# A change to a kernel

A Trainium2 kernel in raw Bass. Each change is traced through the code before it is run; then its result is given, and at the end why.

## The inputs

From the reference program:

~~~python
D_MODEL = 1024
BATCH = 1
SEQ = 256
DEPTH = 1
DEC_BATCH = 1
DEC_SEQ = 2048
PAST_LEN = 512
GRID_W = 64
H_RET = 4
HD_RET = 128
W_RET = H_RET * HD_RET
H_ML = 4
HD_ML = 128
W_ML = H_ML * HD_ML
MIX_W = W_RET + W_ML
N_DIR = 2
IN_COLS = 4 * W_RET + 4 * W_ML + 2 * N_DIR * H_ML
D_FF = 4 * D_MODEL
CHUNK = 128
CONV_W = 3
EPS = 1e-6
ROPE_BASE = 10000.0
F32 = jnp.float32
kernel_name = 'bidir_retention_mlstm_hybrid_dit_step'
_drawn_inputs = setup_inputs
def setup_inputs(seed: int = 0) -> dict:
    key = jax.random.key(seed)
    ks = jax.random.split(key, 26)
    def nrm(k, shape, s):
        return jax.random.normal(k, shape, F32) * s
    hidx = jnp.arange(H_RET, dtype=F32)
    gam = 1.0 - 2.0 ** (-5.0 - hidx)
    base_logit = jnp.log(gam) - jnp.log1p(-gam)
    f_bias = jnp.linspace(3.0, 6.0, H_ML, dtype=F32)
    i_b = nrm(ks[16], (DEPTH, N_DIR, 1, H_ML), 0.1)
    f_b = f_bias + nrm(ks[17], (DEPTH, N_DIR, 1, H_ML), 0.1)
    return {
        'x_prompt': nrm(ks[0], (BATCH, SEQ, D_MODEL), 1.0),
        'x_sample': nrm(ks[1], (DEC_BATCH, DEC_SEQ, D_MODEL), 1.0),
        'state_ret': nrm(ks[2], (DEC_BATCH, DEPTH, N_DIR, H_RET, HD_RET, HD_RET), 0.5),
        'state_mlstm_C': nrm(ks[3], (DEC_BATCH, DEPTH, N_DIR, H_ML, HD_ML, HD_ML), 0.5),
        'state_mlstm_n': nrm(ks[4], (DEC_BATCH, DEPTH, N_DIR, H_ML, HD_ML), 0.5),
        'state_mlstm_m': nrm(ks[5], (DEC_BATCH, DEPTH, N_DIR, H_ML), 0.5),
        'c': nrm(ks[6], (DEC_BATCH, D_MODEL), 1.0),
        'c_ctx': nrm(ks[7], (D_MODEL,), 1.0),
        'w_ada': nrm(ks[8], (DEPTH, D_MODEL, 6 * D_MODEL), 0.5 * D_MODEL ** -0.5),
        'b_ada': nrm(ks[9], (DEPTH, 6 * D_MODEL), 0.1),
        'norm1_g': 1.0 + nrm(ks[10], (DEPTH, D_MODEL), 0.05),
        'norm2_g': 1.0 + nrm(ks[11], (DEPTH, D_MODEL), 0.05),
        'w_in': nrm(ks[12], (DEPTH, D_MODEL, IN_COLS), D_MODEL ** -0.5),
        'conv_w': nrm(ks[13], (DEPTH, CONV_W, 2 * W_ML), CONV_W ** -0.5),
        'ret_decay_logit': base_logit + nrm(ks[14], (DEPTH, N_DIR, H_RET), 0.1),
        'mlstm_gate_bias': jnp.concatenate([i_b, f_b], axis=2),
        'ret_gn_g': 1.0 + nrm(ks[18], (DEPTH, W_RET), 0.05),
        'mlstm_gn_g': 1.0 + nrm(ks[19], (DEPTH, W_ML), 0.05),
        'w_out': nrm(ks[20], (DEPTH, MIX_W, D_MODEL), MIX_W ** -0.5),
        'w_ff1': nrm(ks[21], (DEPTH, D_MODEL, D_FF), D_MODEL ** -0.5),
        'w_ff2': nrm(ks[22], (DEPTH, D_FF, D_MODEL), D_FF ** -0.5),
        'final_g': 1.0 + nrm(ks[23], (D_MODEL,), 0.05),
    }
def setup_inputs(seed=0):
    import zlib
    import numpy as np
    out = dict(_drawn_inputs(seed))
    spreads = {}
    factors = {'state_ret': 4.597,
     'state_mlstm_C': 4.732,
     'state_mlstm_n': 8.0,
     'state_mlstm_m': 8.0,
     'ret_gn_g': 8.0,
     'mlstm_gn_g': 8.0,
     'norm2_g': 4.447}
    for name, (base, spread) in spreads.items():
        noise = np.random.default_rng([zlib.crc32(name.encode()), seed]).standard_normal(out[name].shape)
        drawn = base * np.exp(spread * noise) if base else spread * noise
        out[name] = __import__('jax').numpy.asarray(drawn.astype(out[name].dtype))
    for name, factor in factors.items():
        out[name] = (out[name] * factor).astype(out[name].dtype)
    return out
~~~

## The kernel

This version passes the check below. Parts that the changes do not touch are left out, as marked.

~~~python
from contextlib import ExitStack
import concourse.bass as bass
from concourse import mybir
# ... lines 4 to 9 stand in the diff
KT = D // P
HEADS = 4
HD = 128
W = HEADS * HD
AUG = HD + 1
CTX = 256
LAT = 2048
CTX_TILES = CTX // P
TILES = (CTX + LAT) // P
PAIRS = TILES // 2
TOKENS = CTX + LAT
FF = 4 * D
FF_CHUNKS = FF // P
BLK = 512
MOD = 6 * D
EPS = 1e-6
# ... lines 26 to 28 left out
ROWS = 8
FAR = 1e30
def over_tiles(engine, body):
    for j in range(2):
        body(0, j, 0)
    with engine.Fori(1, PAIRS) as pair:
        for j in range(2):
# ... lines 36 to 43 stand in the diff
            "mqk": dram("mqk_rows", [TOKENS + 4, 2 * W]),
            "mqk2": dram("conv_rows", [TOKENS, 2 * W]),
            "gate": dram("gate_rows_out", [TOKENS, D]),
            "rows": dram("scalar_rows", [5 * ROWS, TOKENS]),
            "mdec": dram("backward_decays", [TILES, HEADS]),
# ... lines 49 to 55 stand in the diff
            def sb(name, shape):
                return c2.enter_context(nc.sbuf_tensor(name, shape, F32))
            keep = {
                "ident": ident,
                "grows": sb("grows", [P, TOKENS]),
                "mret": sb("mret", [P, HEADS, P]),
                "qdec": sb("qdec", [P, 2, HEADS, P]),
# ... lines 63 to 67 left out
            gate_rows(nc, a, s, keep, out)
            backward_scan(nc, a, s, keep, out)
            forward_scan(nc, a, s, keep, out)
        keep = {"ident": ident}
        output(nc, a, s, keep)
        mlp(nc, a, s, keep, out)
class Scope:
# ... lines 75 to 82 stand in the diff
        self.sems.append(self.nc.alloc_semaphore(name=f"{self.name}_{name}"))
        return self.sems[-1]
# ... lines 85 to 90 stand in the diff
    with ExitStack() as ctx:
        m = Scope(nc, ctx, "mod")
        cond = m.sb("cond", [P, 2, KT])
        sig = m.sb("sig", [P, 2, KT])
        act_c = m.sb("act", [P, 2, KT])
        w = m.sb("w", [P, RING, KT, BLK])
        bias = m.sb("bias", [2, RING, BLK])
        row = m.sb("row", [2, 2, BLK])
        acc = m.ps("acc", [P, 2, BLK])
        cond_loaded, sig_done, silu_done = m.sem("cond_loaded"), m.sem("sig_done"), m.sem("silu_done")
        w_loaded = [m.sem(f"w_loaded{j}") for j in range(RING)]
        product, row_ready = m.sem("product"), m.sem("row_ready")
        row_stored = [m.sem(f"row_stored{j}") for j in range(2)]
        ident_loaded = m.sem("ident_loaded")
        w_ada = a["w_ada"][0].rearrange("(p k) n -> p k n", k=KT)
        block = ctx.enter_context(nc.Block())
# ... lines 107 to 113 left out
        def _(sp):
            sp.dma_start(cond[:, 0, :], a["c_ctx"].rearrange("(p k) -> p k", k=KT)).then_inc(cond_loaded, 16)
            sp.dma_start(cond[:, 1, :], a["c"][0].rearrange("(p k) -> p k", k=KT)).then_inc(cond_loaded, 16)
            sp.dma_start(keep["ident"][:, :], a["ident"]).then_inc(ident_loaded, 16)
            def load(r, j):
                n = r * RING + j
                if not (isinstance(r, int) and r == 0):
                    sp.wait_ge(row_ready, n - RING + 1)
                sp.dma_start(w[:, j, :, :], w_ada[:, :, bass.ts(n, BLK)]).then_inc(w_loaded[j], 16)
                sp.dma_start(bias[:, j, :], a["b_ada"][0:1, bass.ts(n, BLK)].to_broadcast([2, BLK])
                             ).then_inc(w_loaded[j], 16)
            over_blocks(sp, load)
            sp.wait_ge(ident_loaded, 16)
        @block.scalar
        def _(act):
            act.wait_ge(cond_loaded, 32)
            act.activation(sig[:, :, :], cond[:, :, :], ACT.Sigmoid).then_inc(sig_done, 1)
        @block.tensor
        def _(pe):
            pe.wait_ge(silu_done, 1)
            def multiply(r, j):
                n = r * RING + j
                pe.wait_ge(w_loaded[j], 32 * (r + 1))
                if not (isinstance(r, int) and n < 2):
                    pe.wait_ge(row_ready, n - 1)
                for k in range(KT):
                    last = pe.matmul(acc[0:2, j % 2, :], act_c[:, :, k], w[:, j, k, :], start=(k == 0), stop=(k == KT - 1))
                last.then_inc(product, 1)
            over_blocks(pe, multiply)
        @block.vector
        def _(dve):
            dve.wait_ge(sig_done, 1)
            dve.tensor_tensor(act_c[:, :, :], cond[:, :, :], sig[:, :, :], ALU.mult).then_inc(silu_done, 1)
            def add_bias(r, j):
                n = r * RING + j
                dve.wait_ge(product, n + 1)
                if not (isinstance(r, int) and n < 2):
                    dve.wait_ge(row_stored[j % 2], 16 * (2 * r + j // 2))
                dve.tensor_tensor(row[:, j % 2, :], acc[0:2, j % 2, :], bias[:, j, :], ALU.add).then_inc(row_ready, 1)
            over_blocks(dve, add_bias)
        @block.gpsimd
        def _(pool):
            def store(r, j):
                n = r * RING + j
                pool.wait_ge(row_ready, n + 1)
                pool.dma_start(s["mod"][:, bass.ts(n, BLK)], row[:, j % 2, :]).then_inc(row_stored[j % 2], 16)
            over_blocks(pool, store)
            for j in range(2):
                pool.wait_ge(row_stored[j], 16 * NB // 2)
# ... lines 163 to 167 left out
def projection(nc, a, s, keep):
    NB = 8
    ident = keep["ident"]
    with ExitStack() as ctx:
# ... lines 172 to 177 left out
        hT = m.sb("hT", [P, 2, KT, P])
# ... lines 179 to 183 left out
        scale = m.sb("scale", [P, D])
        rope = m.sb("rope", [P, 2, 2, HD // 2])
        turn = m.sb("turn", [P, 2, HEADS, HD // 2])
        junk = m.sb("junk", [P, D])
        ssq = m.sb("ssq", [P, 2])
        mean = m.sb("mean", [P, 2])
        rstd = m.sb("rstd", [P, 2])
        power = m.sb("power", [P, 1])
        zrow = m.sb("zrow", [4, 2 * W])
        acc = m.ps("acc", [P, 4, BLK])
        tps = m.ps("tps", [P, KT, P])
        gps = m.ps("gps", [P, BLK])
        w_loaded = [m.sem(f"w_loaded{n}") for n in range(NB)]
        wg_loaded, gb_loaded = m.sem("wg_loaded"), m.sem("gb_loaded")
        gb_zero, wg_zero, wg_ready = m.sem("gb_zero"), m.sem("wg_zero"), m.sem("wg_ready")
        mod_loaded, gnorm_loaded = m.sem("mod_loaded"), m.sem("gnorm_loaded")
        scale_ready = m.sem("scale_ready")
        x_loaded = [m.sem(f"x_loaded{j}") for j in range(2)]
        ssq_ready, mean_ready, rstd_ready = m.sem("ssq_ready"), m.sem("mean_ready"), m.sem("rstd_ready")
        scaled, h_ready = m.sem("scaled"), m.sem("h_ready")
        transposed, hT_ready = m.sem("transposed"), m.sem("hT_ready")
        product, gate_product = m.sem("product"), m.sem("gate_product")
# ... lines 206 to 212 left out
        power_ready = m.sem("power_ready")
        block = ctx.enter_context(nc.Block())
# ... lines 215 to 218 left out
            def load(pair, j, seq):
                t = 2 * pair + j
                if seq == 1:
                    sp.wait_ge(transposed, t - 1)
                src = a["x_sample"][0, bass.ts(t - CTX_TILES, P), :] if seq else a["x_prompt"][0, bass.ts(t, P), :]
                sp.dma_start(x[:, j, :], src).then_inc(x_loaded[j], 16)
                if seq:
                    sp.wait_ge(staged[1], t - 1)
                    sp.dma_start(rope[:, j, :, :], a["rope"][bass.ts(t - CTX_TILES, P), :, :]).then_inc(x_loaded[j], 16)
# ... lines 228 to 423 left out
def gate_rows(nc, a, s, keep, out):
    G = 64
# ... lines 426 to 435 left out
        final = m.sb("final", [G, 4, TILES, P])
# ... lines 437 to 449 left out
        block = ctx.enter_context(nc.Block())
# ... lines 451 to 459 left out
        def _(sp):
            sp.dma_start(logit[:, :], a["ret_decay_logit"].rearrange("o d h -> o (d h)").to_broadcast([P, 8])
                         ).then_inc(loaded, 16)
            sp.dma_start(shapes[:, :, :], a["shapes"]).then_inc(loaded, 16)
            sp.dma_start(cols[:, :], a["cols"]).then_inc(loaded, 16)
            sp.wait_ge(m_zero, 1)
            for d in range(2):
                sp.dma_start(m_in[32 * d:32 * d + 4, CTX_TILES:CTX_TILES + 1],
                             a["state_mlstm_m"][0, 0, d, :].rearrange("(h o) -> h o", o=1)).then_inc(m_loaded, 16)
# ... lines 469 to 562 left out
        def _(pool):
            pool.memset(m_in[:, :], 0.0).then_inc(m_zero, 1)
            pool.wait_ge(dve_step, DV_FINAL + 3 + 5)
            for kind, src in ((U, ping), (EN, pong), (WE, cum_b), (MX, logi), (WI, logf)):
                for d in range(2):
                    at = kind * ROWS + 4 * d
                    pool.dma_start(s["rows"][at:at + 4, :], src[32 * d:32 * d + 4, :, :].rearrange("p c t -> p (c t)")
                                   ).then_inc(stored, 16)
            for d in range(2):
                pool.dma_start(out["m"][0, 0, d, :].rearrange("(h o) -> h o", o=1), m_ctx[32 * d:32 * d + 4, :]
                               ).then_inc(stored, 16)
            pool.dma_start(s["mdec"].rearrange("c (h o) -> h c o", o=1), logf[32:36, :, 0:1], allow_slow_non_contiguous=True
                           ).then_inc(stored, 16)
            pool.wait_ge(stored, 13 * 16)
# ... lines 577 to 594 left out
        at = slice(W + h * AUG, W + (h + 1) * AUG)
        last = dve.scalar_tensor_tensor(out=new[:, at], in0=old[:, at], scalar=mdec(h),
                                        in1=kv_ml(h), op0=ALU.mult, op1=ALU.add)
# ... lines 598 to 626 left out
        block = ctx.enter_context(nc.Block())
# ... lines 628 to 660 left out
        def _(act):
            def silu(pair, j, seq):
                r = 2 * pair + j
                act.wait_ge(conv_sum, r + 1)
                if seq:
                    act.wait_ge(q_ready, r - 1)
                act.activation(sig[:, j, :], xs[:, j, 1, :], ACT.Sigmoid).then_inc(sig_ready, 1)
            over_tiles(act, silu)
# ... lines 669 to 754 left out
def forward_scan(nc, a, s, keep, out):
    ident = keep["ident"]
    with ExitStack() as ctx:
# ... lines 758 to 780 left out
        mean = m.sb("mean", [P, 8])
        var = m.sb("var", [P, 8])
        rstd = m.sb("rstd", [P, 8])
        power = m.sb("power", [P, 8])
# ... lines 785 to 802 left out
        squared, normed, y_ready = m.sem("squared"), m.sem("normed"), m.sem("y_ready")
        y_stored = [m.sem(f"y_stored{j}") for j in range(2)]
        zeroed, cached, ctx_stored = m.sem("zeroed"), m.sem("cached"), m.sem("ctx_stored")
        power_ready = m.sem("power_ready")
        block = ctx.enter_context(nc.Block())
# ... lines 808 to 867 left out
        def _(pe):
            def chunk_step(pair, j, seq):
# ... lines 870 to 896 left out
                for d in range(2):
                    for h in range(HEADS):
                        at = slice(W + h * AUG, W + (h + 1) * AUG)
                        pe.matmul(num(d, h), aml[:, d, h, :], v1[:, j, h, :], start=True, stop=False)
                        last = pe.matmul(num(d, h), mlq(d, h), (state if d == 0 else bst)[:, j, at],
# ... lines 902 to 905 left out
                for h in range(HEADS):
                    at = slice(h * HD, (h + 1) * HD)
                    pe.matmul(sc[:, 0, at], kret[:, at], qkv[:, j, 2, at], start=True, stop=True)
                for h in range(HEADS):
                    last = pe.matmul(kvm(h), kml[:, h * HD:(h + 1) * HD], v1[:, j, h, :], start=True, stop=True)
# ... lines 911 to 913 left out
        def _(dve):
# ... lines 915 to 917 left out
            def chunk_step(pair, j, seq):
# ... lines 919 to 924 left out
                for d in range(2):
                    for h in range(HEADS):
                        last = dve.scalar_tensor_tensor(out=wts[:, d, h, :], in0=wide[:, j, 0, 4 * d + h, :],
# ... lines 928 to 941 left out
                for d in range(2):
                    last = dve.tensor_tensor(aml[:, d, :, :], sc[:, 1, :].rearrange("p (h t) -> p h t", h=HEADS),
# ... lines 944 to 957 left out
                for d, dst in ((0, o[:, HEADS:2 * HEADS, :]), (1, hb[:, :, :])):
                    last = dve.tensor_tensor(dst.rearrange("p (b g) e -> p b g e", g=2), head_sum(d),
# ... lines 960 to 963 left out
                dve.tensor_tensor(o[:, HEADS:2 * HEADS, :], o[:, HEADS:2 * HEADS, :], hb[:, :, :], ALU.add).then_inc(o_ready, 1)
# ... lines 965 to 972 left out
                dve.tensor_reduce(mean[:, :], o[:, :, :], AX_X, ALU.add).then_inc(norm_step, 1)
                dve.wait_ge(norm_step, 5 * c + 1)
                dve.tensor_scalar(mean[:, :], mean[:, :], 1.0 / HD, None, ALU.mult).then_inc(norm_step, 1)
                dve.wait_ge(norm_step, 5 * c + 2)
                wide_mean = mean[:, :].rearrange("p (h o) -> p h o", o=1).to_broadcast([P, 2 * HEADS, HD])
                dve.tensor_tensor(o[:, :, :], o[:, :, :], wide_mean, ALU.subtract).then_inc(centred, 1)
                dve.wait_ge(squared, c + 1)
                dve.wait_ge(centred, c + 1)
                dve.tensor_reduce(var[:, :], y[:, j, :].rearrange("p (h e) -> p h e", e=HD), AX_X, ALU.add).then_inc(norm_step, 1)
                dve.wait_ge(norm_step, 5 * c + 3)
                dve.tensor_scalar(var[:, :], var[:, :], 1.0 / HD, EPS, ALU.mult, ALU.add).then_inc(norm_step, 1)
                dve.wait_ge(norm_step, 5 * c + 5)
                wide_std = rstd[:, :].rearrange("p (h o) -> p h o", o=1).to_broadcast([P, 2 * HEADS, HD])
                dve.tensor_tensor(y[:, j, :].rearrange("p (h e) -> p h e", e=HD), o[:, :, :], wide_std, ALU.mult).then_inc(normed, 1)
                dve.wait_ge(normed, c + 1)
                dve.tensor_tensor(y[:, j, :], y[:, j, :], gate[:, j, :], ALU.mult).then_inc(y_ready, 1)
            over_tiles(dve, chunk_step)
        @block.gpsimd
        def _(pool):
            for j in range(2):
                last = pool.memset(v1[:, j, :, HD:AUG], 1.0)
            last.then_inc(ones_ready, 1)
            pool.memset(power[:, :], -0.5).then_inc(power_ready, 1)
            pool.wait_ge(power_ready, 1)
            def chunk_step(pair, j, seq):
# ... lines 998 to 1000 left out
                pool.tensor_tensor(kret[:, :].rearrange("p (h e) -> p h e", h=HEADS),
                                   qkv[:, j, 1, :].rearrange("p (h e) -> p h e", h=HEADS),
                                   keep["kdec"][:, 0:4].rearrange("p (h o) -> p h o", o=1).to_broadcast([P, HEADS, HD]),
                                   ALU.mult).then_inc(kret_ready, 1)
                pool.wait_ge(cols_ready, c + 1)
                pool.tensor_tensor(kml[:, :].rearrange("p (h e) -> p h e", h=HEADS),
                                   qk[:, j, W:2 * W].rearrange("p (h e) -> p h e", h=HEADS),
                                   cols[:, WE, 0:4].rearrange("p (h o) -> p h o", o=1).to_broadcast([P, HEADS, HD]),
                                   ALU.mult).then_inc(kml_ready, 1)
                pool.wait_ge(norm_step, 5 * c + 4)
                pool.tensor_tensor(rstd[:, :], var[:, :], power[:, :], ALU.pow).then_inc(norm_step, 1)
                pool.wait_ge(y_ready, c + 1)
                pool.dma_start(s["y"][bass.ts(c, P), :], y[:, j, :]).then_inc(y_stored[j], 16)
            over_tiles(pool, chunk_step)
            for j in range(2):
                pool.wait_ge(y_stored[j], 16 * PAIRS)
def output(nc, a, s, keep):
# ... lines 1018 to 1030 stand in the diff
        gain = m.sb("gain", [P, D])
        junk = m.sb("junk", [P, D])
        ssq = m.sb("ssq", [P, 2])
        rstd = m.sb("rstd", [P, 2])
        mean = m.sb("mean", [P, 2])
        power = m.sb("power", [P, 1])
# ... lines 1037 to 1045 stand in the diff
        x1_stored = [m.sem(f"x1_stored{j}") for j in range(2)]
        hT_stored = [m.sem(f"hT_stored{j}") for j in range(2)]
        power_ready = m.sem("power_ready")
        block = ctx.enter_context(nc.Block())
        @block.sync
        def _(sp):
            def load(pair, j, seq):
                t = 2 * pair + j
                if seq:
                    sp.wait_ge(x1_ready, t - 1)
                sp.dma_start(y[:, j, :], s["y"][bass.ts(t, P), :]).then_inc(loaded[j], 16)
                src = a["x_sample"][0, bass.ts(t - CTX_TILES, P), :] if seq else a["x_prompt"][0, bass.ts(t, P), :]
                sp.dma_start(x[:, j, :], src).then_inc(loaded[j], 16)
            for j in range(2):
# ... lines 1060 to 1066 stand in the diff
                                 ).then_inc(mod_loaded, 16)
            sp.dma_start(gain[:, :], a["norm2_g"].to_broadcast([P, D])).then_inc(mod_loaded, 16)
            with sp.Fori(1, PAIRS) as pair:
                for j in range(2):
                    load(pair, j, 1)
        @block.scalar
        def _(act):
            def tile_step(pair, j, seq):
# ... lines 1075 to 1117 stand in the diff
                                         op0=ALU.add, op1=ALU.mult).then_inc(scale_ready, 1)
# ... lines 1119 to 1125 stand in the diff
                dve.tensor_tensor(x1[:, j, :], acc[:, j, :, :].rearrange("p n c -> p (n c)"), g1[:, seq, :], ALU.mult
                                  ).then_inc(gated, 1)
                dve.wait_ge(gated, t + 1)
                dve.wait_ge(loaded[j], 32 * (pair + 1))
                dve.tensor_tensor(x1[:, j, :], x1[:, j, :], x[:, j, :], ALU.add).then_inc(x1_ready, 1)
                dve.wait_ge(ssq_ready, t + 1)
                dve.tensor_scalar(mean[:, j:j + 1], ssq[:, j:j + 1], 1.0 / D, EPS, ALU.mult, ALU.add).then_inc(rstd_step, 1)
                dve.wait_ge(rstd_step, 2 * t + 2)
                if seq:
                    dve.wait_ge(h_T, t - 1)
                dve.scalar_tensor_tensor(out=h[:, j, :], in0=x1[:, j, :], scalar=rstd[:, j:j + 1], in1=scale[:, seq, :],
# ... lines 1137 to 1142 stand in the diff
            pool.memset(power[:, :], -0.5).then_inc(power_ready, 1)
            pool.wait_ge(power_ready, 1)
            def store(pair, j, seq):
                t = 2 * pair + j
                pool.wait_ge(x1_ready, t + 1)
# ... lines 1148 to 1325 stand in the diff
        "b_ada", "norm1_g", "norm2_g", "w_in", "conv_w", "ret_decay_logit", "mlstm_gate_bias", "ret_gn_g", "mlstm_gn_g",
        "w_out", "w_ff1", "w_ff2", "final_g"]
_OUTS = [("y_p", (1, 256, 1024)), ("y_s", (1, 2048, 1024)), ("ret", (1, 1, 2, 4, 128, 128)), ("C", (1, 1, 2, 4, 128, 128)),
         ("n", (1, 1, 2, 4, 128)), ("m", (1, 1, 2, 4))]
def shape_constants():
    import numpy as np
    i = np.arange(128, dtype=np.float32)
# ... lines 1333 to 1337 left out
    rows = np.arange(2048, dtype=np.float32) // 64
    grid_cols = np.arange(2048, dtype=np.float32) % 64
    inv = (10000.0 ** (-np.arange(32, dtype=np.float64) / 32)).astype(np.float32)
# ... lines 1341 to 1359 left out
~~~

## The check

Each version is built for the chip and then run in the instruction-level simulator with its race detector on. The run must end, and the outputs must be finite and agree with the reference within bounds. A version can fail by a data race, a semaphore race, a deadlock, NaN or inf, wrong values, a read of memory that it has not written, or a refusal by the build. The simulator fills memory that was never written with NaN and refuses most reads of bytes that still belong to an earlier tile. The race detector takes semaphore waits and drains, with what follows from them, as order. Queue order serves between TensorE's matmuls and transposes, except in the row-tile case below; on another engine it does not order a compute instruction's write after an earlier compute instruction's read, whatever the distance. It also counts as data races, when nothing orders them, two engines on one PSUM bank and 32-partition quadrant, reads included; two matmuls from different row tiles of one tiling mode into one bank and quadrant; and two Pool instructions in which different Q7 cores both read or both write the same 16 partitions, the cores being counted from each operand's start partition. A wait on an engine's compute instruction covers its earlier compute instructions. Most reads of SBUF or PSUM bytes last written under another tensor's name are refused, padding included.

## Change 1, to the kernel above

~~~diff
--- before.py
+++ after.py
@@ -4,6 +4,7 @@
 ALU = mybir.AluOpType
 ACT = mybir.ActivationFunctionType
 F32 = mybir.dt.float32
+F32R = mybir.dt.float32r
 AX_X = mybir.AxisListType.X
 P = 128
 D = 1024
@@ -36,8 +37,8 @@
             body(pair, j, 1)
 def build(nc, a, out):
     with ExitStack() as ctx:
-        def dram(name, shape):
-            return nc.dram_tensor(name, shape, F32).ap()
+        def dram(name, shape, dtype=F32):
+            return nc.dram_tensor(name, shape, dtype).ap()
         s = {
             "mod": dram("mod_rows", [2, MOD]),
             "qkv": dram("qkv_rows", [TOKENS, 4 * W]),
@@ -49,7 +50,7 @@
             "bst": dram("backward_states", [TILES, P, STATE]),
             "y": dram("mixed_rows", [TOKENS, D]),
             "x1": dram("residual_rows", [TOKENS, D]),
-            "h2T": dram("mlp_in", [P, KT, TOKENS]),
+            "h2T": dram("mlp_in", [P, 2, KT, TOKENS], F32R),
         }
         ident = ctx.enter_context(nc.sbuf_tensor("ident", [P, P], F32))
         with ExitStack() as c2:
@@ -75,8 +76,8 @@
     def __init__(self, nc, ctx, name):
         self.nc, self.ctx, self.name, self.sems = nc, ctx, name, []
         ctx.callback(self.close)
-    def sb(self, name, shape):
-        return self.ctx.enter_context(self.nc.sbuf_tensor(f"{self.name}_{name}", shape, F32))
+    def sb(self, name, shape, dtype=F32):
+        return self.ctx.enter_context(self.nc.sbuf_tensor(f"{self.name}_{name}", shape, dtype))
     def ps(self, name, shape):
         return self.ctx.enter_context(self.nc.psum_tensor(f"{self.name}_{name}", shape, F32))
     def sem(self, name):
@@ -85,6 +86,12 @@
     def close(self):
         self.nc.clear_and_free_semaphores(self.sems)
         self.nc.all_engine_barrier()
+def product(pe, acc, n, left, right):
+    for k in range(n):
+        pe.matmul(acc, left(1, k), right(0, k), start=(k == 0), stop=False)
+        pe.matmul(acc, left(0, k), right(1, k), start=False, stop=False)
+        last = pe.matmul(acc, left(0, k), right(0, k), start=False, stop=(k == n - 1))
+    return last
 def modulation(nc, a, s, keep):
     NB = MOD // BLK
     RING = 4
@@ -1018,13 +1025,14 @@
     ident = keep["ident"]
     with ExitStack() as ctx:
         m = Scope(nc, ctx, "out")
-        w = m.sb("w", [P, KT, D])
+        w = m.sb("w", [P, 2, KT, D], F32R)
+        raw = m.sb("raw", [P, KT, BLK])
         y = m.sb("y", [P, 2, D])
         x = m.sb("x", [P, 2, D])
-        yT = m.sb("yT", [P, 2, KT, P])
+        yT = m.sb("yT", [P, 2, 2, KT, P], F32R)
         x1 = m.sb("x1", [P, 2, D])
         h = m.sb("h", [P, 2, D])
-        hT = m.sb("hT", [P, 2, KT, P])
+        hT = m.sb("hT", [P, 2, 2, KT, P], F32R)
         g1 = m.sb("g1", [P, 2, D])
         shift = m.sb("shift", [P, 2, D])
         scale = m.sb("scale", [P, 2, D])
@@ -1037,9 +1045,10 @@
         yT_ps = m.ps("yT_ps", [P, KT, P])
         hT_ps = m.ps("hT_ps", [P, KT, P])
         acc = m.ps("acc", [P, 2, 2, BLK])
+        w_hi, w_lo, yT_lo, hT_lo = m.sem("w_hi"), m.sem("w_lo"), m.sem("yT_lo"), m.sem("hT_lo")
         w_loaded, mod_loaded, scale_ready = m.sem("w_loaded"), m.sem("mod_loaded"), m.sem("scale_ready")
         loaded = [m.sem(f"loaded{j}") for j in range(2)]
-        y_T, yT_ready, product = m.sem("y_T"), m.sem("yT_ready"), m.sem("product")
+        y_T, yT_ready, product_done = m.sem("y_T"), m.sem("yT_ready"), m.sem("product_done")
         gated, x1_ready, ssq_ready = m.sem("gated"), m.sem("x1_ready"), m.sem("ssq_ready")
         rstd_step, scaled, h_ready = m.sem("rstd_step"), m.sem("scaled"), m.sem("h_ready")
         h_T, hT_ready = m.sem("h_T"), m.sem("hT_ready")
@@ -1060,7 +1069,8 @@
                 load(0, j, 0)
             w_out = a["w_out"][0].rearrange("(k p) n -> p k n", p=P)
             for n in range(2):
-                sp.dma_start(w[:, :, n * BLK:(n + 1) * BLK], w_out[:, :, n * BLK:(n + 1) * BLK]).then_inc(w_loaded, 16)
+                sp.wait_ge(w_lo, n)
+                sp.dma_start(raw[:, :, :], w_out[:, :, n * BLK:(n + 1) * BLK]).then_inc(w_loaded, 16)
             for seq in range(2):
                 for dst, at in ((g1, 2), (shift, 3), (scale, 4)):
                     sp.dma_start(dst[:, seq, :], s["mod"][seq:seq + 1, at * D:(at + 1) * D].to_broadcast([P, D])
@@ -1075,43 +1085,49 @@
                 t = 2 * pair + j
                 act.wait_ge(y_T, t + 1)
                 if seq:
-                    act.wait_ge(product, t - 1)
-                act.activation(yT[:, j, :, :], yT_ps[:, :, :], ACT.Copy).then_inc(yT_ready, 1)
+                    act.wait_ge(product_done, t - 1)
+                act.activation(yT[:, j, 0, :, :], yT_ps[:, :, :], ACT.Copy).then_inc(yT_ready, 1)
                 act.wait_ge(x1_ready, t + 1)
                 act.wait_ge(ssq_ready, t)
                 if seq:
                     act.wait_ge(rstd_step, 2 * (t - 1))
                 act.activation(junk[:, :], x1[:, j, :], ACT.Square, accum_out=ssq[:, j:j + 1]).then_inc(ssq_ready, 1)
                 act.wait_ge(h_T, t + 1)
-                act.wait_ge(hT_stored[j], 16 * pair)
-                act.activation(hT[:, j, :, :], hT_ps[:, :, :], ACT.Copy).then_inc(hT_ready, 1)
+                act.wait_ge(hT_stored[j], 32 * pair)
+                act.activation(hT[:, j, 0, :, :], hT_ps[:, :, :], ACT.Copy).then_inc(hT_ready, 1)
+            for n in range(2):
+                act.wait_ge(w_loaded, 16 * (n + 1))
+                act.activation(w[:, 0, :, n * BLK:(n + 1) * BLK], raw[:, :, :], ACT.Copy).then_inc(w_hi, 1)
             over_tiles(act, tile_step)
         @block.tensor
         def _(pe):
-            pe.wait_ge(w_loaded, 32)
+            pe.wait_ge(w_lo, 2)
             def tile_step(pair, j, seq):
                 t = 2 * pair + j
                 pe.wait_ge(loaded[j], 32 * (pair + 1))
-                pe.wait_ge(yT_ready, t)
+                pe.wait_ge(yT_lo, t)
                 for k in range(KT):
                     last = pe.transpose(yT_ps[:, k, :], y[:, j, k * P:(k + 1) * P], ident[:, :])
                 last.then_inc(y_T, 1)
-                pe.wait_ge(yT_ready, t + 1)
+                pe.wait_ge(yT_lo, t + 1)
                 if seq:
                     pe.wait_ge(gated, t - 1)
                 for n in range(2):
-                    for k in range(KT):
-                        last = pe.matmul(acc[:, j, n, :], yT[:, j, k, :], w[:, k, n * BLK:(n + 1) * BLK],
-                                         start=(k == 0), stop=(k == KT - 1))
-                last.then_inc(product, 1)
+                    last = product(pe, acc[:, j, n, :], KT, lambda part, k: yT[:, j, part, k, :],
+                                   lambda part, k: w[:, part, k, n * BLK:(n + 1) * BLK])
+                last.then_inc(product_done, 1)
                 pe.wait_ge(h_ready, t + 1)
-                pe.wait_ge(hT_ready, t)
+                pe.wait_ge(hT_lo, t)
                 for k in range(KT):
                     last = pe.transpose(hT_ps[:, k, :], h[:, j, k * P:(k + 1) * P], ident[:, :])
                 last.then_inc(h_T, 1)
             over_tiles(pe, tile_step)
         @block.vector
         def _(dve):
+            for n in range(2):
+                dve.wait_ge(w_hi, n + 1)
+                at = slice(n * BLK, (n + 1) * BLK)
+                dve.tensor_tensor(w[:, 1, :, at], raw[:, :, :], w[:, 0, :, at].bitcast(F32), ALU.subtract).then_inc(w_lo, 1)
             dve.wait_ge(mod_loaded, 7 * 16)
             for seq in range(2):
                 dve.scalar_tensor_tensor(out=scale[:, seq, :], in0=scale[:, seq, :], scalar=1.0, in1=gain[:, :],
@@ -1119,7 +1135,10 @@
             dve.wait_ge(scale_ready, 2)
             def tile_step(pair, j, seq):
                 t = 2 * pair + j
-                dve.wait_ge(product, t + 1)
+                dve.wait_ge(yT_ready, t + 1)
+                dve.tensor_tensor(yT[:, j, 1, :, :], yT_ps[:, :, :], yT[:, j, 0, :, :].bitcast(F32), ALU.subtract
+                                  ).then_inc(yT_lo, 1)
+                dve.wait_ge(product_done, t + 1)
                 dve.wait_ge(x1_stored[j], 16 * pair)
                 if seq:
                     dve.wait_ge(h_ready, t - 1)
@@ -1137,6 +1156,9 @@
                                          op0=ALU.mult, op1=ALU.mult).then_inc(scaled, 1)
                 dve.wait_ge(scaled, t + 1)
                 dve.tensor_tensor(h[:, j, :], h[:, j, :], shift[:, seq, :], ALU.add).then_inc(h_ready, 1)
+                dve.wait_ge(hT_ready, t + 1)
+                dve.tensor_tensor(hT[:, j, 1, :, :], hT_ps[:, :, :], hT[:, j, 0, :, :].bitcast(F32), ALU.subtract
+                                  ).then_inc(hT_lo, 1)
             over_tiles(dve, tile_step)
         @block.gpsimd
         def _(pool):
@@ -1148,178 +1170,230 @@
                 pool.dma_start(s["x1"][bass.ts(t, P), :], x1[:, j, :]).then_inc(x1_stored[j], 16)
                 pool.wait_ge(rstd_step, 2 * t + 1)
                 pool.tensor_tensor(rstd[:, j:j + 1], mean[:, j:j + 1], power[:, 0:1], ALU.pow).then_inc(rstd_step, 1)
-                pool.wait_ge(hT_ready, t + 1)
-                pool.dma_start(s["h2T"][:, :, bass.ts(t, P)], hT[:, j, :, :]).then_inc(hT_stored[j], 16)
+                pool.wait_ge(hT_lo, t + 1)
+                for part in range(2):
+                    pool.dma_start(s["h2T"][:, part, :, bass.ts(t, P)], hT[:, j, part, :, :]).then_inc(hT_stored[j], 16)
             over_tiles(pool, store)
             for j in range(2):
                 pool.wait_ge(x1_stored[j], 16 * PAIRS)
-                pool.wait_ge(hT_stored[j], 16 * PAIRS)
+                pool.wait_ge(hT_stored[j], 32 * PAIRS)
 def mlp(nc, a, s, keep, out):
-    BLOCKS = [(at, min(BLK, TOKENS - at)) for at in range(0, TOKENS, BLK)]
-    NBL = len(BLOCKS)
+    HALF = TILES // 2
+    HT = HALF * P
+    BLOCKS = 3
+    SIZE = HT // BLOCKS
+    PB = SIZE // P
+    CHUNK_PAIRS = FF_CHUNKS // 2
     with ExitStack() as ctx:
         m = Scope(nc, ctx, "mlp")
-        hT = m.sb("hT", [P, KT, TOKENS])
-        total = m.sb("total", [P, TILES, D])
-        w1 = m.sb("w1", [P, 2, KT, P])
-        w2 = m.sb("w2", [P, 2, D])
-        fT = m.sb("fT", [P, 2, TOKENS])
-        up = m.ps("up", [P, 2, BLK])
+        hT = m.sb("hT", [P, 2, KT, HT], F32R)
+        total = m.sb("total", [P, HALF, D])
+        raw1 = m.sb("raw1", [P, 2, KT, P])
+        raw2 = m.sb("raw2", [P, 2, D])
+        w1 = m.sb("w1", [P, 2, 2, KT, P], F32R)
+        w2 = m.sb("w2", [P, 2, 2, D], F32R)
+        rel = m.sb("rel", [P, 2, SIZE])
+        sq = m.sb("sq", [P, 2, SIZE])
+        fT = m.sb("fT", [P, 2, 2, HT], F32R)
+        x1 = m.sb("x1", [P, 2, D])
+        g2 = m.sb("g2", [P, D])
+        gain = m.sb("gain", [P, D])
+        ssq = m.sb("ssq", [P, 2])
+        mean = m.sb("mean", [P, 2])
+        rstd = m.sb("rstd", [P, 2])
+        power = m.sb("power", [P, 1])
+        up = m.ps("up", [P, BLOCKS, BLK])
         down = m.ps("down", [P, 4, BLK])
-        hT_loaded = [m.sem(f"hT_loaded{i}") for i in range(NBL)]
+        hT_loaded = [m.sem(f"hT_loaded{i}") for i in range(BLOCKS)]
         w_loaded = [m.sem(f"w_loaded{j}") for j in range(2)]
-        total_zero = m.sem("total_zero")
-        up_done, relu_done, squared = m.sem("up_done"), m.sem("relu_done"), m.sem("squared")
+        w_hi, w_lo = m.sem("w_hi"), m.sem("w_lo")
+        up_done, relu_done, sq_ready, f_hi, f_lo = (m.sem(n) for n in ("up_done", "relu_done", "sq_ready", "f_hi", "f_lo"))
         down_done, added = m.sem("down_done"), m.sem("added")
+        g2_loaded, gain_loaded, power_ready = m.sem("g2_loaded"), m.sem("gain_loaded"), m.sem("power_ready")
+        gated, x2_ready, ssq_ready = m.sem("gated"), m.sem("x2_ready"), m.sem("ssq_ready")
+        mean_ready, rstd_ready, y_ready = m.sem("mean_ready"), m.sem("rstd_ready"), m.sem("y_ready")
+        x1_loaded = [m.sem(f"x1_loaded{j}") for j in range(2)]
+        y_stored = [m.sem(f"y_stored{j}") for j in range(2)]
         w_ff1 = a["w_ff1"][0].rearrange("(k p) f -> p k f", p=P)
         w_ff2 = a["w_ff2"][0]
-        matmuls = ctx.enter_context(ExitStack())
-        block = matmuls.enter_context(nc.Block())
-        def bank(j, i):
-            return (NBL * j + i) % 2
-        def over_chunks(engine, body):
+        block = ctx.enter_context(nc.Block())
+        def down_bank(j, t, n):
+            return (2 * HALF * j + 2 * t + n) % 4
+        def over_chunks(engine, half, body):
+            lead = half * CHUNK_PAIRS
             for j in range(2):
-                body(0, j)
-            with engine.Fori(1, FF_CHUNKS // 2) as pair:
+                body(lead, j, half)
+            with engine.Fori(lead + 1, lead + CHUNK_PAIRS) as pair:
                 for j in range(2):
-                    body(pair, j)
+                    body(pair, j, half)
         @block.sync
         def _(sp):
-            def load(pair, j):
+            def load_w(pair, j, half):
                 f = 2 * pair + j
-                if not isinstance(pair, int):
-                    sp.wait_ge(down_done, 2 * TILES * (f - 1))
-                sp.dma_start(w1[:, j, :, :], w_ff1[:, :, bass.ts(f, P)]).then_inc(w_loaded[j], 16)
-                sp.dma_start(w2[:, j, :], w_ff2[bass.ts(f, P), :]).then_inc(w_loaded[j], 16)
-            load(0, 0)
-            for i, (at, size) in enumerate(BLOCKS):
-                sp.dma_start(hT[:, :, at:at + size], s["h2T"][:, :, at:at + size]).then_inc(hT_loaded[i], 16)
-            load(0, 1)
-            with sp.Fori(1, FF_CHUNKS // 2) as pair:
-                for j in range(2):
-                    load(pair, j)
+                at = f - half * FF_CHUNKS
+                if not (isinstance(pair, int) and pair == 0):
+                    sp.wait_ge(w_lo, 2 * (f - 1))
+                sp.dma_start(raw1[:, j, :, :], w_ff1[:, :, bass.ts(at, P)]).then_inc(w_loaded[j], 16)
+                sp.dma_start(raw2[:, j, :], w_ff2[bass.ts(at, P), :]).then_inc(w_loaded[j], 16)
+            def load_x1(t):
+                if t >= 2:
+                    sp.wait_ge(y_stored[t % 2], 16 * (t // 2))
+                sp.dma_start(x1[:, t % 2, :], s["x1"][t * P:(t + 1) * P, :]).then_inc(x1_loaded[t % 2], 16)
+            sp.dma_start(gain[:, :], a["final_g"].rearrange("(o n) -> o n", o=1).to_broadcast([P, D])).then_inc(gain_loaded, 16)
+            for half in range(2):
+                lead = half * CHUNK_PAIRS
+                if half:
+                    sp.wait_ge(up_done, BLOCKS * FF_CHUNKS)
+                for i in range(BLOCKS):
+                    for part in range(2):
+                        sp.dma_start(hT[:, part, :, i * SIZE:(i + 1) * SIZE],
+                                     s["h2T"][:, part, :, half * HT + i * SIZE:half * HT + (i + 1) * SIZE]
+                                     ).then_inc(hT_loaded[i], 16)
+                    if i == 0:
+                        load_w(lead, 0, half)
+                load_w(lead, 1, half)
+                for i in range(2):
+                    load_x1(half * HALF + i)
+                with sp.Fori(lead + 1, lead + CHUNK_PAIRS) as pair:
+                    for j in range(2):
+                        load_w(pair, j, half)
+                for t in range(half * HALF, (half + 1) * HALF):
+                    if t == CTX_TILES:
+                        sp.wait_ge(gated, CTX_TILES)
+                    if t in (0, CTX_TILES):
+                        seq = int(t == CTX_TILES)
+                        sp.dma_start(g2[:, :], s["mod"][seq:seq + 1, 5 * D:6 * D].to_broadcast([P, D])).then_inc(g2_loaded, 16)
+                    if t + 2 < (half + 1) * HALF:
+                        load_x1(t + 2)
         @block.scalar
         def _(act):
-            def activate(pair, j):
+            def activate(pair, j, half):
                 f = 2 * pair + j
-                for i, (at, size) in enumerate(BLOCKS):
-                    q = NBL * f + i
+                for i in range(BLOCKS):
+                    q = BLOCKS * f + i
+                    b = (BLOCKS * j + i) % 2
+                    ahead = not (isinstance(pair, int) and q < 2)
                     act.wait_ge(up_done, q + 1)
-                    if not isinstance(pair, int) and i == 0:
-                        act.wait_ge(down_done, 2 * TILES * (f - 1))
-                    act.activation(fT[:, j, at:at + size], up[:, bank(j, i), 0:size], ACT.Relu
-                                   ).then_inc(relu_done, 1)
+                    if ahead:
+                        act.wait_ge(f_hi, q - 1)
+                    act.activation(rel[:, b, :], up[:, i, 0:SIZE], ACT.Relu).then_inc(relu_done, 1)
+                    if ahead:
+                        act.wait_ge(f_lo, q - 1)
                     act.wait_ge(relu_done, q + 1)
-                    act.activation(fT[:, j, at:at + size], fT[:, j, at:at + size], ACT.Square).then_inc(squared, 1)
-            over_chunks(act, activate)
+                    act.activation(sq[:, b, :], rel[:, b, :], ACT.Square).then_inc(sq_ready, 1)
+                    if i == 0 and not (isinstance(pair, int) and f < 2):
+                        act.wait_ge(down_done, 2 * HALF * (f - 1))
+                    act.activation(fT[:, j, 0, i * SIZE:(i + 1) * SIZE], rel[:, b, :], ACT.Square).then_inc(f_hi, 1)
+            for half in range(2):
+                over_chunks(act, half, activate)
+                for t in range(half * HALF, (half + 1) * HALF):
+                    act.wait_ge(x2_ready, t + 1)
+                    if t:
+                        act.wait_ge(ssq_ready, t)
+                    if t >= 2:
+                        act.wait_ge(mean_ready, t - 1)
+                    act.activation(total[:, t % HALF, :], x1[:, t % 2, :], ACT.Square, accum_out=ssq[:, t % 2:t % 2 + 1]
+                                   ).then_inc(ssq_ready, 1)
         @block.tensor
         def _(pe):
-            def multiply(pair, j):
+            def multiply(pair, j, half):
                 f = 2 * pair + j
-                pe.wait_ge(w_loaded[j], 32 * (pair + 1))
-                for i, (at, size) in enumerate(BLOCKS):
-                    q = NBL * f + i
+                pe.wait_ge(w_lo, 2 * f + 1)
+                for i in range(BLOCKS):
                     if isinstance(pair, int) and j == 0:
-                        pe.wait_ge(hT_loaded[i], 16)
-                    if not (isinstance(pair, int) and q < 2):
-                        pe.wait_ge(relu_done, q - 1)
-                    for k in range(KT):
-                        last = pe.matmul(up[:, bank(j, i), 0:size], w1[:, j, k, :], hT[:, k, at:at + size],
-                                         start=(k == 0), stop=(k == KT - 1))
+                        pe.wait_ge(hT_loaded[i], 32 * (half + 1))
+                    if not (isinstance(pair, int) and f == 0):
+                        pe.wait_ge(relu_done, BLOCKS * (f - 1) + i + 1)
+                    last = product(pe, up[:, i, 0:SIZE], KT, lambda part, k: w1[:, j, part, k, :],
+                                   lambda part, k: hT[:, part, k, i * SIZE:(i + 1) * SIZE])
                     last.then_inc(up_done, 1)
-                for t in range(TILES):
-                    if t * P % BLK == 0:
-                        pe.wait_ge(squared, NBL * f + t * P // BLK + 1)
+                pe.wait_ge(w_lo, 2 * f + 2)
+                for t in range(HALF):
+                    if t % PB == 0:
+                        pe.wait_ge(f_lo, BLOCKS * f + t // PB + 1)
                     for n in range(2):
-                        q = 2 * TILES * f + 2 * t + n
+                        q = 2 * HALF * f + 2 * t + n
                         if not (isinstance(pair, int) and q < 4):
                             pe.wait_ge(added, q - 3)
-                        pe.matmul(down[:, (2 * t + n) % 4, :], fT[:, j, t * P:(t + 1) * P], w2[:, j, n * BLK:(n + 1) * BLK],
-                                  start=True, stop=True).then_inc(down_done, 1)
-            over_chunks(pe, multiply)
+                        last = product(pe, down[:, down_bank(j, t, n), :], 1, lambda part, k: fT[:, j, part, t * P:(t + 1) * P],
+                                       lambda part, k: w2[:, j, part, n * BLK:(n + 1) * BLK])
+                        last.then_inc(down_done, 1)
+            for half in range(2):
+                over_chunks(pe, half, multiply)
         @block.vector
         def _(dve):
-            dve.wait_ge(total_zero, 1)
-            def add(pair, j):
+            def add(pair, j, half):
                 f = 2 * pair + j
-                for t in range(TILES):
+                first = isinstance(pair, int) and pair == half * CHUNK_PAIRS and j == 0
+                for i in range(BLOCKS):
+                    q = BLOCKS * f + i
+                    b = (BLOCKS * j + i) % 2
+                    dve.wait_ge(f_hi, q + 1)
+                    at = slice(i * SIZE, (i + 1) * SIZE)
+                    dve.tensor_tensor(fT[:, j, 1, at], sq[:, b, :], fT[:, j, 0, at].bitcast(F32), ALU.subtract).then_inc(f_lo, 1)
+                for t in range(HALF):
                     for n in range(2):
-                        q = 2 * TILES * f + 2 * t + n
+                        q = 2 * HALF * f + 2 * t + n
                         dst = total[:, t, n * BLK:(n + 1) * BLK]
                         dve.wait_ge(down_done, q + 1)
-                        if not (isinstance(pair, int) and f == 0):
-                            dve.wait_ge(added, q - 2 * TILES + 1)
-                        dve.tensor_tensor(dst, dst, down[:, (2 * t + n) % 4, :], ALU.add).then_inc(added, 1)
-            over_chunks(dve, add)
+                        if first:
+                            dve.tensor_copy(dst, down[:, down_bank(j, t, n), :]).then_inc(added, 1)
+                        else:
+                            dve.wait_ge(added, q - 2 * HALF + 1)
+                            dve.tensor_tensor(dst, dst, down[:, down_bank(j, t, n), :], ALU.add).then_inc(added, 1)
+            def finish(t):
+                j = t % 2
+                f = total[:, t % HALF, :]
+                if t in (0, CTX_TILES):
+                    dve.wait_ge(g2_loaded, 16 * (1 + int(t == CTX_TILES)))
+                dve.tensor_tensor(f, f, g2[:, :], ALU.mult).then_inc(gated, 1)
+                dve.wait_ge(gated, t + 1)
+                dve.wait_ge(x1_loaded[j], 16 * (t // 2 + 1))
+                dve.tensor_tensor(x1[:, j, :], x1[:, j, :], f, ALU.add).then_inc(x2_ready, 1)
+            def scale(t):
+                j = t % 2
+                dve.wait_ge(ssq_ready, t + 1)
+                dve.tensor_scalar(mean[:, j:j + 1], ssq[:, j:j + 1], 1.0 / D, EPS, ALU.mult, ALU.add).then_inc(mean_ready, 1)
+                dve.wait_ge(rstd_ready, t + 1)
+                dve.wait_ge(x2_ready, t + 1)
+                dve.scalar_tensor_tensor(out=x1[:, j, :], in0=x1[:, j, :], scalar=rstd[:, j:j + 1], in1=gain[:, :],
+                                         op0=ALU.mult, op1=ALU.mult).then_inc(y_ready, 1)
+            dve.wait_ge(gain_loaded, 16)
+            for half in range(2):
+                over_chunks(dve, half, add)
+                dve.wait_ge(added, 2 * HALF * FF_CHUNKS * (half + 1))
+                first, end = half * HALF, (half + 1) * HALF
+                finish(first)
+                for t in range(first, end):
+                    if t + 1 < end:
+                        finish(t + 1)
+                    scale(t)
         @block.gpsimd
         def _(pool):
-            pool.memset(total[:, :, :], 0.0).then_inc(total_zero, 1)
-        matmuls.close()
-        final = ctx.enter_context(nc.Block())
-        flat = hT[:, :, :].rearrange("p k t -> p (k t)")
-        x1 = flat[:, 0:2 * D].rearrange("p (j n) -> p j n", j=2)
-        g2 = flat[:, 2 * D:4 * D].rearrange("p (j n) -> p j n", j=2)
-        gain = flat[:, 4 * D:5 * D]
-        junk = flat[:, 5 * D:6 * D]
-        ssq = flat[:, 6 * D:6 * D + 2]
-        rstd = flat[:, 6 * D + 2:6 * D + 4]
-        mean = flat[:, 6 * D + 4:6 * D + 6]
-        power = flat[:, 6 * D + 6:6 * D + 7]
-        power_ready = m.sem("power_ready")
-        mod_loaded, gated, x2_ready, ssq_ready = m.sem("mod_loaded"), m.sem("gated"), m.sem("x2_ready"), m.sem("ssq_ready")
-        rstd_step, y_ready = m.sem("rstd_step"), m.sem("y_ready")
-        x1_loaded = [m.sem(f"x1_loaded{j}") for j in range(2)]
-        y_stored = [m.sem(f"y_stored{j}") for j in range(2)]
-        @final.sync
-        def _(sp):
-            for seq in range(2):
-                sp.dma_start(g2[:, seq, :], s["mod"][seq:seq + 1, 5 * D:6 * D].to_broadcast([P, D])).then_inc(mod_loaded, 16)
-            sp.dma_start(gain, a["final_g"].rearrange("(o n) -> o n", o=1).to_broadcast([P, D])).then_inc(mod_loaded, 16)
-            def load(pair, j, seq):
-                t = 2 * pair + j
-                if seq:
-                    sp.wait_ge(y_stored[j], 16 * pair)
-                sp.dma_start(x1[:, j, :], s["x1"][bass.ts(t, P), :]).then_inc(x1_loaded[j], 16)
-            over_tiles(sp, load)
-        @final.scalar
-        def _(act):
-            def square(pair, j, seq):
-                t = 2 * pair + j
-                act.wait_ge(x2_ready, t + 1)
-                act.wait_ge(ssq_ready, t)
-                if seq:
-                    act.wait_ge(rstd_step, 2 * (t - 1))
-                act.activation(junk, x1[:, j, :], ACT.Square, accum_out=ssq[:, j:j + 1]).then_inc(ssq_ready, 1)
-            over_tiles(act, square)
-        @final.vector
-        def _(dve):
-            dve.wait_ge(mod_loaded, 48)
-            def tile_step(pair, j, seq):
-                t = 2 * pair + j
-                f = total[:, bass.ds(t, 1), :].rearrange("p o n -> p (o n)")
-                dve.tensor_tensor(f, f, g2[:, seq, :], ALU.mult).then_inc(gated, 1)
-                dve.wait_ge(gated, t + 1)
-                dve.wait_ge(x1_loaded[j], 16 * (pair + 1))
-                dve.tensor_tensor(x1[:, j, :], x1[:, j, :], f, ALU.add).then_inc(x2_ready, 1)
-                dve.wait_ge(ssq_ready, t + 1)
-                dve.tensor_scalar(mean[:, j:j + 1], ssq[:, j:j + 1], 1.0 / D, EPS, ALU.mult, ALU.add).then_inc(rstd_step, 1)
-                dve.wait_ge(rstd_step, 2 * t + 2)
-                dve.wait_ge(x2_ready, t + 1)
-                dve.scalar_tensor_tensor(out=x1[:, j, :], in0=x1[:, j, :], scalar=rstd[:, j:j + 1], in1=gain,
-                                         op0=ALU.mult, op1=ALU.mult).then_inc(y_ready, 1)
-            over_tiles(dve, tile_step)
-        @final.gpsimd
-        def _(pool):
+            def split_w(pair, j, half):
+                f = 2 * pair + j
+                ahead = not (isinstance(pair, int) and f < 2)
+                pool.wait_ge(w_loaded[j], 32 * (pair + 1))
+                for i, (raw, parts) in enumerate(((raw1[:, j, :, :].rearrange("p k n -> p (k n)"),
+                                                   w1[:, j, :, :, :].rearrange("p c k n -> p c (k n)")),
+                                                  (raw2[:, j, :], w2[:, j, :, :]))):
+                    if ahead:
+                        pool.wait_ge(up_done if i == 0 else down_done, (BLOCKS if i == 0 else 2 * HALF) * (f - 1))
+                    pool.tensor_copy(parts[:, 0, :], raw).then_inc(w_hi, 1)
+                    pool.wait_ge(w_hi, 2 * f + i + 1)
+                    pool.tensor_tensor(parts[:, 1, :], raw, parts[:, 0, :].bitcast(F32), ALU.subtract).then_inc(w_lo, 1)
             pool.memset(power[:, :], -0.5).then_inc(power_ready, 1)
             pool.wait_ge(power_ready, 1)
-            def store(pair, j, seq):
-                t = 2 * pair + j
-                pool.wait_ge(rstd_step, 2 * t + 1)
-                pool.tensor_tensor(rstd[:, j:j + 1], mean[:, j:j + 1], power[:, 0:1], ALU.pow).then_inc(rstd_step, 1)
-                pool.wait_ge(y_ready, t + 1)
-                dst = out["y_s"][0, bass.ts(t - CTX_TILES, P), :] if seq else out["y_p"][0, bass.ts(t, P), :]
-                pool.dma_start(dst, x1[:, j, :]).then_inc(y_stored[j], 16)
-            over_tiles(pool, store)
+            for half in range(2):
+                over_chunks(pool, half, split_w)
+                for t in range(half * HALF, (half + 1) * HALF):
+                    j = t % 2
+                    pool.wait_ge(mean_ready, t + 1)
+                    pool.tensor_tensor(rstd[:, j:j + 1], mean[:, j:j + 1], power[:, 0:1], ALU.pow).then_inc(rstd_ready, 1)
+                    pool.wait_ge(y_ready, t + 1)
+                    dst = out["y_p"][0, t * P:(t + 1) * P, :] if t < CTX_TILES else \
+                        out["y_s"][0, (t - CTX_TILES) * P:(t - CTX_TILES + 1) * P, :]
+                    pool.dma_start(dst, x1[:, j, :]).then_inc(y_stored[j], 16)
             for j in range(2):
                 pool.wait_ge(y_stored[j], 16 * PAIRS)
 _INS = ["x_prompt", "x_sample", "state_ret", "state_mlstm_C", "state_mlstm_n", "state_mlstm_m", "c", "c_ctx", "w_ada",
~~~

### Trace

**1. Hunks in order.**
- `F32R` is added; `dram` and `Scope.sb` take a dtype; `h2T` becomes `[P, 2, KT, TOKENS]` F32R.
- A module-level `product(pe, acc, n, left, right)` issues three matmuls per k (lo·hi, hi·lo, hi·hi).
- `output`: `w`, `yT`, `hT` gain a part axis in F32R; `raw [P, KT, BLK]` stages w_out; semaphores `w_hi, w_lo, yT_lo, hT_lo, product_done` appear; DVE makes the low parts; two DMAs store hT.
- `mlp`: rewritten in two halves of 9 tiles, BLOCKS=3, SIZE=384, PB=3, with `rel`, `sq`, split weights from Pool, `up` 3 banks, `down` 4 banks, and a final stage inside the same block.

**2. Name `product`.** `modulation` and `projection` bind a local `product = m.sem(...)`, which shadows the function only there. In `output` the local is renamed `product_done`, so `product(pe, ...)` resolves to the function. `mlp` binds no `product`. Closed.

**3. SBUF space in `output`, bytes per partition.** w 2·8·1024·4 = 65536; raw 8·512·4 = 16384; y, x, x1, h at 8192 each = 32768; yT and hT at 2·2·8·128·4 = 16384 each = 32768; g1, shift, scale 24576; gain and junk 8192; ident 512; small 28. Total 180764, against about 208 KiB = 212992. It fits.

**4. SBUF space in `mlp`.** hT 2·8·1152·4 = 73728; total 9·4096 = 36864; raw1 8192; raw2 8192; w1 16384; w2 16384; rel 3072; sq 3072; fT 2·2·1152·4 = 18432; x1 8192; g2 4096; gain 4096; ssq, mean, rstd, power 28; ident 512. Sum: 73728+36864 = 110592; +16384 = 126976; +32768 = 159744; +6144 = 165888; +18432 = 184320; +16384 = 200704; +540 = 201244. The margin is about 11,600 bytes, above 5 KiB. PSUM is 3+4 = 7 banks; in `output` 2+2+4 = 8.

**5. `output` weight split.** SP at n=0 waits `w_lo >= 0` and loads raw; ACT waits 16, writes w hi, `w_hi`=1; DVE waits 1 and writes lo, `w_lo`=1. SP then waits 1 and overwrites raw. ACT's read of raw preceded `w_hi`=1, which preceded DVE, hence `w_lo`=1. At n=1 the same holds, and PE waits `w_lo >= 2`. SP's mod loads follow these, and DVE's `mod_loaded` wait comes after the split, so no cycle. `load(0, j, 0)` stands earlier and waits on nothing.

**6. `output` tile loop.** Does the transpose into yT_ps at t+1 meet ACT or DVE readers? PE waits `yT_lo >= t`, reached after DVE's read of tile t-1, itself after `yT_ready`. ACT and DVE both read yT_ps; DVE waits `yT_ready >= t+1`, so no bank overlap. ACT overwrites yT[j,0] after `product_done >= t-1`, meaning product t-2 is done. DVE's own read of yT[j,0] at t-2 incremented `yT_lo`, PE waited for it, so `product_done` t-2 covers it. DVE overwrites yT[j,1] behind `yT_ready >= t+1`, and ACT had waited `product_done >= t-1`. Closed.

**7. hT in `output`.** ACT waits `hT_stored[j] >= 32*pair`; two stores of 16 each per use of slot j. Can another increment meet it? Pool issues slot j's pair-th stores only after ACT's tile, so the maximum at that point is 32·pair. DVE writes hT[j,1] after `hT_ready >= t+1`, covered by that wait. DVE's previous read of hT[j,0] preceded `hT_lo`, which preceded the stores. For `raw`-free PSUM: hT_ps is rewritten by PE after `hT_lo >= t`. DVE order per tile: yT lo, product, x1, h, hT lo. ACT: yT, square, hT. PE at t+1 needs `yT_lo >= t+1` from DVE's earlier tile, present. A cycle would need DVE's t+1 yT lo to precede something of tile t; it does not. `acc` bank j for t waits `gated >= t-1`.

**8. F32R operand legality.** Every matmul operand through `product` is F32R; writers are ACT, DVE and Pool with F32R outputs, and DMA from an F32R DRAM tensor to F32R SBUF, so no cast. Reads of hi parts use `.bitcast(F32)`. The simulator's rounding of an F32R write decides whether lo is a remainder or zero; with rounding, three products restore precision. If no rounding occurs, lo = 0 and the value is exact apart from the multiply. Transposes use F32 `y` and `ident`, unchanged. DVE reads one PSUM input and one SBUF input in the low-part ops of `yT` and `hT`: legal. Pool touches SBUF only.

**9. `mlp` loads, weights.** f = 2·pair+j with pair running 0..31 across halves (lead 0, then 16); FF_CHUNKS=32, so f is 0..63 and `at` = f − 32·half. SP at f waits `w_lo >= 2(f-1)`: chunk f-2 is fully split, so raw[j] has been read by both Pool operations (`w_hi` wait precedes the second). At lead f=1, wait is 0 and skipped. At half 1, f=32 waits 62. `w_loaded[j]` for f waits 32(pair+1). Load f+2 waits for `w_lo` of f, itself after that wait, so the count cannot be filled by a later load.

**10. Pool split.** For f ≥ 2: w1 waits `up_done >= 3(f-1)`, all ups through f-2 complete; w2 waits `down_done >= 18(f-1)`, downs through f-2. `w_hi` wait 2f+i+1 is the count after this copy. PE waits `w_lo >= 2f+1` for w1 and 2f+2 for w2. Pool's rearranged views: `w1[:, j]` `p c k n -> p c (k n)` merges contiguous axes. Pool copies the same 128 partitions throughout, so each core handles its own 16. Is the WAW of the low part against the prior low part ordered? PE's matmuls consumed them and their completion is waited.

**11. Up loop and PSUM.** up[i] at f waits `relu_done >= 3(f-1)+i+1`, the relu of the same bank in f-1. ACT relu reads up[i] after `up_done >= q+1`. Bank i is three separate banks, 384 floats within 512. ACT rel slot b=(3j+i)%2: q = 6·pair+3j+i, so b = q%2. It writes rel[b] after `f_hi >= q-1`, hence squares of q-2 finished. `sq[b]` write waits `f_lo >= q-1`: DVE finished q-2. The second Square reads rel after the same `relu_done` wait. DVE's read of sq waits `f_hi >= q+1`, whose increment on ACT covers the earlier sq write. fT[j,0] is written after `down_done >= 18(f-1)` at i==0; DVE's read of old fT[j,0] preceded `f_lo`, then PE, then the downs. fT[j,1] is covered transitively.

**12. Deadlock over the DVE order.** DVE for f does the three low parts, then 18 adds. ACT for f, i=2 needs `f_lo >= q-1`, the i=0 one: available. PE ups of f+1 need relus of f, done; PE emits downs of f first, needing adds of f from DVE, which needs `f_hi` for all three blocks of f. ACT for f needs downs of f-2 only. ACT at f, i=0 needs `f_lo >= 3f-1`, i.e. q-2, within f-1. No cycle. down banks: (18j+2t+n)%4 equals q%4 because 36·pair%4 = 0; `added >= q-3` frees it. For f=1, q=18 so the wait applies.

**13. `added` waits.** For a non-first chunk, `added >= q-17`, the add with index q-18 on the same dst. At half 1's first chunk DVE uses `tensor_copy` into total without that wait. Prior accesses to total are, beside the adds (`added` is waited for after the chunk loop) and the g2 multiply (`gated` is waited for in `finish`), ACT's junk Square into `total[:, t % HALF]` and DVE's x1 add. `scale` waited `ssq_ready >= t+1` for each t in half 0, up to 9, so ACT's writes are covered. DVE's add reading f incremented `x2_ready`, waited at `scale`. Closed. ACT's Square overwrites total after `x2_ready >= t+1`.

**14. Half boundary for hT.** SP waits `up_done >= 96` (3·32) before reloading hT: all half-0 ups done. SP is already past its half-0 x1 loads, which wait on `y_stored`. For half 1, `hT_loaded[i] >= 64`; half-0 increments are at most 32. PE half 1 int chunk f=32, j=0 waits it. Good; j=1 follows on the same queue.

**15. x1 ring.** Half 0 loads t=0,1 early, then 2..8 in the tail. Half 1: `load_x1(9)` waits `y_stored[1] >= 64` (t//2=4): tiles 1,3,5,7 stored. `load_x1(10)` waits `y_stored[0] >= 80`: 0,2,4,6,8. Both are met by half 0. But SP places these after `load_w(lead,1)`, not ahead of needed data of half 0. Then t=11.. . Final wait is 16·9 per slot: even tiles 0..16 nine, odd nine. `x1_loaded[j]` waits 16(t//2+1).

**16. g2.** At t=0 the load is issued after the weight loop; DVE waits 16. At t=2 SP waits `gated >= 2`; DVE in loop: finish(0), finish(1), scale(0), finish(2) waiting `g2_loaded >= 32`. SP before that issued load_x1(2) at t=0 (waits y_stored[0] ≥16) and load_x1(3) at t=1, needing y_stored[1] ≥16, i.e. tile 1 stored. Tile 1 requires scale(1), which follows finish(2), which waits `g2_loaded >= 32`, which SP issues only at t=2, after load_x1(3). Is this a real cycle? SP order: t=0: g2 seq 0, then load_x1(2); t=1: load_x1(3) waits `y_stored[1] >= 16*(3//2)` = 16; t=2: g2 seq 1. DVE order: finish(0), finish(1), t=0 body: finish(1), scale(0); t=1 body: finish(2), scale(1). finish(2) opens with `dve.wait_ge(g2_loaded, 32)`. Store of tile 1 waits `y_ready >= 2`, from scale(1). So SP waits on store 1, store 1 on scale(1), scale(1) on finish(2), finish(2) on SP. The cycle closes with no alternative issuer: only SP loads g2.

**17. Recheck of that cycle.** `finish(first)` runs once, then t=0 calls finish(1), scale(0); t=1 calls finish(2) ahead of scale(1). CTX_TILES = 256//128 = 2, and `if t in (0, CTX_TILES)` includes 2. `load_x1(t + 2)` at t=1 satisfies 3 < 9, and `if t >= 2` imposes the wait. Nothing earlier increments `y_stored[1]`. The stall holds on every schedule.

**18. Weighing.** The other places traced are ordered, and space fits. The certain fault is the four-way wait among SP, DVE and Pool near the end of half 0: `y_stored[1]` stays at 0 and `g2_loaded` at 16. The run is expected to stop there, with no earlier fault found.

Verdict before the run: it deadlocks (chance of passing: 3 in 100).

### Result

The version was refused by the build.

~~~text
ValueError: only gpsimd can initiate dmas that cast (dtypes that differ, or float32r to float32r), but attempted to cast in_=AP(tensor=DRamTensorHandle(name='mlp_in', shape=VecI64([128, 2, 8, 2304]), dtype=dt.float32r, base_partition=0, manual_sbuf_range=None, manual_base_name=None, donated_from=None), offset=0, ap=[[36864, 128], [2304, 8], [1, 384]], const_val=None, runtime_checks=(), dep_tracking_offset=None) to out=AP(tensor=SBTensorHandle(name='mlp_hT', shape=VecI64([128, 2, 8, 1152]), dtype=dt.float32r, base_partition=0, manual_sbuf_range=None, manual_base_name=None, donated_from=None), offset=0, ap=[[18432, 128], [1152, 8], [1, 384]], const_val=None, runtime_checks=(), dep_tracking_offset=None)
  line 1431, in kernel: build(nc, args, outs)
  line 74, in build: mlp(nc, a, s, keep, out)
  line 1229, in mlp: @block.sync
  line 1249, in _: sp.dma_start(hT[:, part, :, i * SIZE:(i + 1) * SIZE],
~~~

## Trying a fix

The build refuses the `sp.dma_start` that fills `hT` from `s["h2T"]`. Its source rows hold 2*8*2304 = 36864 elements, its destination rows 2*8*1152 = 18432, and both sides are float32r. Change 1 gave both tensors F32R, and such a copy counts as a cast, which only gpsimd may issue; step 8 took equal dtypes for no cast. The store into `h2T` already stands on Pool. The load moves to Pool as well, with the `up_done` wait of 96 ahead of the second half. Steps 16 and 17 found a separate cycle, mended here too: the second `g2` load moves ahead of `load_x1(3)`.

~~~diff
--- before.py
+++ after.py
@@ -1243,13 +1243,5 @@
             for half in range(2):
                 lead = half * CHUNK_PAIRS
-                if half:
-                    sp.wait_ge(up_done, BLOCKS * FF_CHUNKS)
-                for i in range(BLOCKS):
-                    for part in range(2):
-                        sp.dma_start(hT[:, part, :, i * SIZE:(i + 1) * SIZE],
-                                     s["h2T"][:, part, :, half * HT + i * SIZE:half * HT + (i + 1) * SIZE]
-                                     ).then_inc(hT_loaded[i], 16)
-                    if i == 0:
-                        load_w(lead, 0, half)
+                load_w(lead, 0, half)
                 load_w(lead, 1, half)
                 for i in range(2):
@@ -1259,8 +1251,8 @@
                         load_w(pair, j, half)
                 for t in range(half * HALF, (half + 1) * HALF):
-                    if t == CTX_TILES:
+                    if t == CTX_TILES - 1:
                         sp.wait_ge(gated, CTX_TILES)
-                    if t in (0, CTX_TILES):
-                        seq = int(t == CTX_TILES)
+                    if t in (0, CTX_TILES - 1):
+                        seq = int(t == CTX_TILES - 1)
                         sp.dma_start(g2[:, :], s["mod"][seq:seq + 1, 5 * D:6 * D].to_broadcast([P, D])).then_inc(g2_loaded, 16)
                     if t + 2 < (half + 1) * HALF:
@@ -1386,4 +1378,11 @@
             pool.wait_ge(power_ready, 1)
             for half in range(2):
+                if half:
+                    pool.wait_ge(up_done, BLOCKS * FF_CHUNKS)
+                for i in range(BLOCKS):
+                    for part in range(2):
+                        pool.dma_start(hT[:, part, :, i * SIZE:(i + 1) * SIZE],
+                                       s["h2T"][:, part, :, half * HT + i * SIZE:half * HT + (i + 1) * SIZE]
+                                       ).then_inc(hT_loaded[i], 16)
                 over_chunks(pool, half, split_w)
                 for t in range(half * HALF, (half + 1) * HALF):
~~~

Pool may issue the float32r copies, and each `hT_loaded[i]` still gets 32 per half. Pool reaches the second half's loads after its stores, and nothing before them needs that data. `gated >= 2` comes from `finish(1)`, ahead of `scale(0)`, so the earlier `g2` load waits on nothing circular and overwrites only bytes already read. Space is unchanged. The remaining risk is a further build rule on F32R operands, or the rounding in the three products. Chance of passing: 81 in 100.

The patched version passed the check.

The run confirms that the build accepts the patched version and the check passes; it was not run on a chip. The patch cures the refusal and keeps the split. No run tested the `g2` hunk alone. It adds some order: the second half's `hT` loads now stand behind Pool's store of tile 8, where SP's stood behind `load_x1(8)`. Another place to mend is the dtypes of the load, with `.bitcast(F32)` on both its sides, which no run tried.

## Why change 1 failed

The deciding rule is that a DMA which casts may be started from the GpSimd queue alone. The Trainium skill, under DMA: Bandwidth & Descriptors, states it, and adds that a float32r source is read as float32, so a float32r destination always casts.

Before the change the `h2T` tensor and `hT` were both F32, so the SP load was a plain copy, which any of the DMA queues may issue.

On a chip. The build refuses this version, so no program exists and nothing reaches a chip.

The trace in hindsight. Step 8 went wrong in "DMA from an F32R DRAM tensor to F32R SBUF, so no cast": it did not ask which engine issues the load.

Step 18's "no earlier fault found" therefore fails: the build stops before any wait runs.

The deadlock of steps 16 and 17 follows from the printed code but was not run. The patched version does not have it: it waits for `gated` at 2 and loads the second row of `g2` ahead of `load_x1(3)`, so `finish(2)` no longer depends on tile 1's store.

Step 15's "Both are met by half 0" contradicts step 16, since half 0 would not finish. Step 16's second listing of the DVE order names `finish(1)` twice; the code calls it once, in the body of t=0, as step 17 has it.

To carry over. When a change gives tensors the float32r dtype, check every DMA that touches them for its issuing engine: a float32r destination counts as a cast even from a float32r source, and only the gpsimd queue may issue it. Either issue such a DMA from gpsimd, or, for this load of `hT` from `h2T`, let both sides be seen as F32.
